# A change to a kernel

A Trainium2 kernel in Tile. Each change is traced through the code before it is run; then its result is given, and at the end why.

## The inputs

From the reference program:

~~~python
D_MODEL = 1024
BATCH = 1
SEQ = 1024
DEPTH = 1
GRID_W = 64
CTX_LEN = 256
HEAD_DIM = 64
ATTN_HEADS = 8
ATTN_KV_HEADS = 2
GQA_GROUP = ATTN_HEADS // ATTN_KV_HEADS
RET_HEADS = 8
ATTN_WIDTH = ATTN_HEADS * HEAD_DIM
KV_WIDTH = ATTN_KV_HEADS * HEAD_DIM
RET_WIDTH = RET_HEADS * HEAD_DIM
MIX_WIDTH = ATTN_WIDTH + RET_WIDTH
IN_PROJ_WIDTH = ATTN_WIDTH + 2 * KV_WIDTH + 4 * RET_WIDTH
SPLITS = (ATTN_WIDTH, ATTN_WIDTH + KV_WIDTH, ATTN_WIDTH + 2 * KV_WIDTH,
          ATTN_WIDTH + 2 * KV_WIDTH + RET_WIDTH, ATTN_WIDTH + 2 * KV_WIDTH + 2 * RET_WIDTH,
          ATTN_WIDTH + 2 * KV_WIDTH + 3 * RET_WIDTH)
FFN_HIDDEN = -(-8 * D_MODEL // (3 * 256)) * 256
N_MOD = 6
QBLOCK = 128
RET_CHUNK = 128
ROPE_BASE = 10000.0
ATTN_SCALE = HEAD_DIM ** -0.5
EPS = 1e-6
kernel_name = 'hybrid_gqa_retention_dit_block'
_drawn_inputs = setup_inputs
def setup_inputs(seed: int = 0) -> dict:
    key = jax.random.key(seed)
    ks = jax.random.split(key, 18)
    D = D_MODEL
    nrm = lambda k, shape: jax.random.normal(k, shape, jnp.float32)
    w = lambda k, shape, fan_in, g=1.0: nrm(k, shape) * (g * fan_in ** -0.5)
    gain = lambda k, shape: 1.0 + 0.05 * nrm(k, shape)
    gammas = 1.0 - 2.0 ** (-5.0 - jnp.arange(RET_HEADS, dtype=jnp.float32))
    base = jnp.log(-jnp.log(gammas))
    return {
        'x': nrm(ks[0], (BATCH, SEQ, D)),
        'c': nrm(ks[1], (BATCH, D)),
        'ctx': nrm(ks[2], (BATCH, CTX_LEN, D)),
        'c_ctx': nrm(ks[3], (D,)),
        'w_mod': w(ks[4], (DEPTH, D, N_MOD * D), D, 0.5),
        'b_mod': 0.02 * nrm(ks[5], (DEPTH, N_MOD * D)),
        'g_pre_mix': gain(ks[6], (DEPTH, D)),
        'g_post_mix': gain(ks[7], (DEPTH, D)),
        'g_pre_ffn': gain(ks[8], (DEPTH, D)),
        'g_post_ffn': gain(ks[9], (DEPTH, D)),
        'w_in': w(ks[10], (DEPTH, D, IN_PROJ_WIDTH), D),
        'q_norm_g': gain(ks[11], (DEPTH, HEAD_DIM)),
        'k_norm_g': gain(ks[12], (DEPTH, HEAD_DIM)),
        'ret_decay_fwd': base + 0.1 * nrm(ks[13], (DEPTH, RET_HEADS)),
        'ret_decay_bwd': base + 0.1 * nrm(ks[14], (DEPTH, RET_HEADS)),
        'w_out': w(ks[15], (DEPTH, MIX_WIDTH, D), MIX_WIDTH),
        'w_ffn_in': w(ks[16], (DEPTH, D, 2 * FFN_HIDDEN), D),
        'w_ffn_out': w(ks[17], (DEPTH, FFN_HIDDEN, D), FFN_HIDDEN),
    }
def setup_inputs(seed=0):
    import zlib
    import numpy as np
    out = dict(_drawn_inputs(seed))
    spreads = {}
    factors = {'g_post_mix': 3.746,
     'g_pre_ffn': 2.991,
     'g_post_ffn': 3.8,
     'q_norm_g': 8.0,
     'k_norm_g': 8.0}
    for name, (base, spread) in spreads.items():
        noise = np.random.default_rng([zlib.crc32(name.encode()), seed]).standard_normal(out[name].shape)
        drawn = base * np.exp(spread * noise) if base else spread * noise
        out[name] = __import__('jax').numpy.asarray(drawn.astype(out[name].dtype))
    for name, factor in factors.items():
        out[name] = (out[name] * factor).astype(out[name].dtype)
    return out
~~~

## The kernel

This version passes the check below. Parts that the changes do not touch are left out, as marked.

~~~python
import math
from contextlib import ExitStack
from itertools import chain, islice
import numpy as np
import concourse.bass as bass
import concourse.tile as tile
from concourse import mybir
from concourse._compat import with_exitstack
F32 = mybir.dt.float32
F32R = mybir.dt.float32r
AF = mybir.ActivationFunctionType
ALU = mybir.AluOpType
AX = mybir.AxisListType
PSUM = bass.MemoryType.PSUM
DRAM = bass.MemoryType.DRAM
P = 128
D = 1024
KT = D // P
N_LAT = 1024
N_CTX = 256
LT = N_LAT // P
CT = N_CTX // P
AT = LT + CT
HD = 64
HA = 8
KV = 2
HR = 8
NIN = 2816
# ... lines 29 to 38 stand in the diff
    cst[i, C_ID + i] = 1.0
    cst[i, C_SW + (i + HD) % P] = 1.0
    cst[:, C_POS + 0] = i + 1
    cst[:, C_POS + 1] = P - i
    cst[:, C_POS + 2] = P - 1 - i
    cst[:, C_POS + 3] = i
    cst[:, C_POS + 4:C_POS + 6] = 1.0
    cst[i[:4], C_S2 + i[:4] % 2] = 1.0
    return cst
# ... lines 48 to 55 stand in the diff
    col = np.broadcast_to(np.arange(GRID_W)[None, :], (rows, GRID_W)).reshape(-1).astype(np.float32)
    nf = HD // 4
    inv = np.power(np.float32(10000.0), (-np.arange(nf, dtype=np.float32) / np.float32(nf))).astype(np.float32)
    ang = np.concatenate([row[:, None] * inv, col[:, None] * inv], axis=-1).astype(np.float32)
    c, s = np.cos(ang), np.sin(ang)
    tab = np.concatenate([c, c, -s, s], axis=-1).astype(np.float32)
    return np.ascontiguousarray(tab.reshape(LT, P, 2 * HD).transpose(1, 0, 2))
def weave(*streams):
    live = [[g, n, 0] for g, n in streams]
    while live:
        s = min(live, key=lambda z: z[2] / z[1])
        try:
            next(s[0])
            s[2] += 1
        except StopIteration:
            live.remove(s)
class Later:
    def __init__(self):
        self.now, self.todo = 0, []
    def after(self, steps, fn, *args):
        self.todo.append((self.now + steps, fn, args))
    def step(self, n=1):
# ... lines 78 to 80 left out
        for _, fn, args in due:
            fn(*args)
@with_exitstack
def hybrid_block(ctx: ExitStack, tc, x, c, cx, c_ctx, w_mod, b_mod, g_pre_mix, g_post_mix,
# ... lines 85 to 87 left out
    V, S, G, T = nc.vector, nc.scalar, nc.gpsimd, nc.tensor
    def f(ap):
        return ap.bitcast(F32)
    def h3(ap):
        return ap.rearrange("p (h d) -> p h d", d=HD)
    def row(ap, n):
        return ap.rearrange("(o h) -> o h", o=1).broadcast_to([P, n])
    def split(hi, lo, src, hi_eng):
        if hi_eng is S:
            S.copy(out=hi, in_=src)
        else:
            hi_eng.tensor_copy(out=hi, in_=src)
        V.tensor_tensor(out=lo, in0=src, in1=f(hi), op=ALU.subtract)
    def mm3(acc, ah, al, bh, bl, first, last):
        T.matmul(acc, lhsT=ah, rhs=bh, start=first, stop=False)
        T.matmul(acc, lhsT=ah, rhs=bl, start=False, stop=False)
        T.matmul(acc, lhsT=al, rhs=bh, start=False, stop=last)
    dram = ctx.enter_context(tc.tile_pool(name="dram", bufs=1, space=DRAM))
    d_p = dram.tile([N_LAT + N_CTX, NIN], F32, name="d_p")
    d_r = dram.tile([N_LAT, 512], F32, name="d_r")
    d_x = dram.tile([N_LAT, D], F32, name="d_x")
    const = ctx.enter_context(tc.tile_pool(name="const", bufs=1))
    small = ctx.enter_context(tc.tile_pool(name="small", bufs=2))
    ident = const.tile([P, P], F32, name="ident")
    mhalf = const.tile([P, HA], F32, name="mhalf")
    V.memset(mhalf, -0.5)
    ab = const.tile([P, 2, KT], F32, name="ab")
    gate = [const.tile([P, D], F32, name=f"gate{i}") for i in range(2)]
    gp = ctx.enter_context(tc.tile_pool(name="gp", bufs=4))
    mT = {}
    kvs = ExitStack()
# ... lines 119 to 127 stand in the diff
    nc.scalar.dma_start(out=cst, in_=cst_d)
    V.tensor_copy(out=ident, in_=cst[:, C_ID:C_ID + P])
    sel = bc.tile([P, 2, P], F32R, name="sel")
    V.tensor_copy(out=sel, in_=cst[:, :2 * P].rearrange("p (a b) -> p a b", b=P))
    identr, SW = sel[:, 0, :], sel[:, 1, :]
    pos = cst[:, C_POS:C_POS + 6]
    ones2 = cst[:, C_POS + 4:C_POS + 6]
    onesf = bc.tile([P, P], F32, name="onesf")
    V.memset(onesf, 1.0)
    ps = ctx.enter_context(tc.tile_pool(name="ps", bufs=4, space=PSUM))
    ps1 = ExitStack()
    pp = ps1.enter_context(tc.tile_pool(name="pp1", bufs=4, space=PSUM))
    def sbank(dt=F32):
        return ps.tile([P, 512], dt, tag="s", name="sb")
    def rsqrt_mean(dst, ssq, n, w):
        V.tensor_scalar(out=ssq, in0=ssq, scalar1=1.0 / n, scalar2=EPS, op0=ALU.mult, op1=ALU.add)
        G.tensor_tensor(out=dst, in0=ssq, in1=mhalf[:, 0:w], op=ALU.pow)
    ph1 = ExitStack()
    hp = ph1.enter_context(tc.tile_pool(name="hp", bufs=1, side="right"))
    hT = [hp.tile([P, 2, KT, P], F32R, name=f"hT{t}") for t in range(AT)]
# ... lines 148 to 153 left out
    for r0, n, src in ((64, 8, c), (72, 8, c_ctx), (0, 48, b_mod), (48, 8, g_pre_mix), (56, 8, g_pre_ffn)):
        nc.sync.dma_start(out=vec_r[r0:r0 + n, :], in_=src.rearrange("(r p) -> r p", p=P))
    bk = sbank()
    T.transpose(out=bk[:, 0:80], in_=vec_r, identity=ident[:80, :80])
    vec = bc.tile([P, 80], F32, name="vec")
    V.tensor_copy(out=vec, in_=bk[:, 0:80])
    bmod = vec[:, 0:48]
    sc = bc.tile([P, KT, 2], F32, name="sc")
    sc4 = bc.tile([P, KT, 4], F32R, name="sc4")
    S.activation(out=sc, in_=vec[:, 64:80].rearrange("p (w k) -> p k w", w=2), func=AF.Silu)
    split(sc4[:, :, 0:2], sc4[:, :, 2:4], sc, V)
    wm_r = w_mod.rearrange("(k p) n -> p k n", p=P)
    a0 = bc.tile([P, KT, 2], F32, name="a0")
    b0 = bc.tile([P, KT, 2], F32, name="b0")
    def modulation(blk):
        mb = sbank()
        for k in range(0, KT, 2):
            wt = xp.tile([P, 2, 512], F32, tag="x", name="wm")
            nc.sync.dma_start(out=wt, in_=wm_r[:, k:k + 2, blk * 512:(blk + 1) * 512])
            for i in range(2):
                h = wp.tile([P, 512], F32R, tag="whi", name="wmh")
                l = wp.tile([P, 512], F32R, tag="wlo", name="wml")
                split(h, l, wt[:, i, :], S)
                T.matmul(mb[0:4, :], lhsT=sc4[:, k + i, :], rhs=h, start=(k + i == 0), stop=False)
                T.matmul(mb[0:4, :], lhsT=sc4[:, k + i, :], rhs=l, start=False, stop=(k + i == KT - 1))
        mr = hw.tile([4, 512], F32, tag="ht", name="mr")
        S.copy(out=mr, in_=mb[0:4, :])
        mt = sbank()
        for i in range(4):
            T.matmul(mt[:, 2 * i:2 * i + 2], lhsT=mr[:, i * P:(i + 1) * P], rhs=cst[0:4, C_S2:C_S2 + 2], start=True, stop=True)
        k0 = (blk % 2) * 4
        dst = (b0 if blk < 2 else a0)[:, k0:k0 + 4, :]
        V.tensor_tensor(out=dst, in0=mt[:, 0:8].rearrange("p (k w) -> p k w", w=2),
                        in1=bmod[:, blk * 4:blk * 4 + 4].unsqueeze(2).broadcast_to([P, 4, 2]), op=ALU.add)
        if blk >= 2:
            V.tensor_scalar(out=dst, in0=dst, scalar1=1.0, scalar2=None, op0=ALU.add)
            V.tensor_tensor(out=dst, in0=dst, in1=vec[:, 48 + k0:52 + k0].unsqueeze(2).broadcast_to([P, 4, 2]), op=ALU.mult)
# ... lines 191 to 194 left out
    def prep_norm(xn):
        jk = hw.tile([P, KT, P], F32, tag="ht", name="jk")
        ss = small.tile([P, 2], F32, tag="ss0", name="ss0")
        S.activation(out=jk.rearrange("p k n -> p (k n)"), in_=xn, func=AF.Square, accum_out=ss[:, 0:1])
        rsqrt_mean(ss[:, 1:2], ss[:, 0:1], D, 1)
        V.tensor_scalar(out=xn, in0=xn, scalar1=ss[:, 1:2], scalar2=None, op0=ALU.mult)
    def prep(t, xn):
        ht = hw.tile([P, KT, P], F32, tag="ht", name="ht")
        wi = 0 if t < LT else 1
        for b in range(2):
            tb = sbank()
            for i in range(4):
                k = b * 4 + i
                T.transpose(out=tb[:, i * P:(i + 1) * P], in_=xn[:, k * P:(k + 1) * P], identity=ident)
            for i in range(4):
                k = b * 4 + i
                S.activation(out=ht[:, k, :], in_=tb[:, i * P:(i + 1) * P], func=AF.Identity,
                             scale=a0[:, k, wi:wi + 1], bias=b0[:, k, wi:wi + 1])
        split(hT[t][:, 0], hT[t][:, 1], ht, V)
    rawp = None
    def load_group(c0, n):
        hi, lo = [], []
        for kt in range(KT):
            if rawp is not None:
                raw = rawp.tile([P, 512], F32, tag="raw", name="raw")
                nc.sync.dma_start(out=raw[:, :n], in_=w_in[kt * P:(kt + 1) * P, c0:c0 + n])
            elif kt % 2 == 0:
                two = xp.tile([P, 2, 512], F32, tag="x", name="raw2")
                nc.sync.dma_start(out=two, in_=w_in.rearrange("(k p) n -> p k n", p=P)[:, kt:kt + 2, c0:c0 + n])
# ... lines 224 to 228 left out
            split(h[:, :n], l[:, :n], raw[:, :n], S)
            hi.append(h)
            lo.append(l)
        return hi, lo
    def proj(t, w, s0, n):
        pb = pp.tile([P, 512], F32, tag="pb", name="pb")[:, 0:n]
        for kt in range(KT):
            mm3(pb, hT[t][:, 0, kt, :], hT[t][:, 1, kt, :], w[0][kt][:, s0:s0 + n], w[1][kt][:, s0:s0 + n],
                kt == 0, kt == KT - 1)
        return pb
    def rope_to(pool, dst, src, t, nh):
        t1 = pool.tile([P, 512], F32, tag="r1", name="r1", bufs=1)[:, :nh * HD].rearrange("p (h d) -> p h d", d=HD)
        t2 = pool.tile([P, 512], F32, tag="r2", name="r2", bufs=1)[:, :nh * HD].rearrange("p (h d) -> p h d", d=HD)
        cb = rope[:, t, 0:HD].unsqueeze(1).broadcast_to([P, nh, HD])
        V.tensor_tensor(out=t1, in0=src, in1=cb, op=ALU.mult)
        for hf in range(2):
            sb = rope[:, t, HD + hf * 32:HD + (hf + 1) * 32].unsqueeze(1).broadcast_to([P, nh, 32])
            V.tensor_tensor(out=t2[:, :, hf * 32:(hf + 1) * 32], in0=src[:, :, (1 - hf) * 32:(2 - hf) * 32], in1=sb, op=ALU.mult)
        G.tensor_tensor(out=dst, in0=t1, in1=t2, op=ALU.add)
    def head_rstd(src, nh):
        sq = wk1.tile([P, 512], F32, tag="sq", name="sq", bufs=2)[:, :nh * HD].rearrange("p (h d) -> p h d", d=HD)
        S.activation(out=sq, in_=src, func=AF.Square)
        ss = small.tile([P, HA], F32, tag="ss", name="ss")
        rs = small.tile([P, HA], F32, tag="rs", name="rs")
        V.tensor_reduce(out=ss[:, :nh], in_=sq, axis=AX.X, op=ALU.add)
        rsqrt_mean(rs[:, :nh], ss[:, :nh], HD, nh)
        return sq, rs
    def head_norm(dst, src, sr, gi, nh):
        sq, rs = sr
        V.tensor_tensor(out=sq, in0=src, in1=rs[:, :nh].unsqueeze(2).broadcast_to([P, nh, HD]), op=ALU.mult)
        G.tensor_tensor(out=dst, in0=sq, in1=gq[:, gi, :].unsqueeze(1).broadcast_to([P, nh, HD]), op=ALU.mult)
# ... lines 260 to 262 left out
        return stp.tile([P, 512], F32, tag="st", name="st", bufs=2)
    def group_a(t, w):
        pb = proj(t, w, 0, 512)
        st = stage()
        if t < LT:
            rope_to(stp, h3(st[:, 0:256]), h3(pb[:, 0:256]), t, 4)
            S.copy(out=st[:, 256:512], in_=pb[:, 256:512])
        else:
            S.copy(out=st, in_=pb)
        spill(t, st, 1536, 512)
    def group_b(t, w):
        st = stage()
        if t < LT:
            pb = proj(t, w, 0, 512)
            rope_to(stp, h3(st), h3(pb), t, 8)
            spill(t, st, 1024, 512)
        else:
            pb = proj(t, w, 256, 256)
            S.copy(out=st[:, 0:256], in_=pb)
            spill(t, st, 1280, 256)
    def group_c(t, w):
        pb = proj(t, w, 0, 512 if t < LT else 256)
        kb, vb = h3(pb[:, 0:128]), h3(pb[:, 128:256])
        if t < LT:
            st = stage()
# ... lines 288 to 300 stand in the diff
            kr_ = wk1.tile([P, KV, HD], F32, tag="kr", name="kr")
            rope_to(stp, kr_, kn, t, KV)
            kn = kr_
        ks = wk1.tile([P, KV, 3 * HD + 1], F32R, tag="ks", name="ks", bufs=2)
        S.copy(out=ks[:, :, 0:HD], in_=kn)
        S.copy(out=ks[:, :, HD:2 * HD], in_=kn)
        V.tensor_tensor(out=ks[:, :, 2 * HD:3 * HD], in0=kn, in1=f(ks[:, :, 0:HD]), op=ALU.subtract)
        V.tensor_copy(out=ks[:, :, 3 * HD:3 * HD + 1], in_=ones2.unsqueeze(2))
        late.after(1, keys, ks, kt_i)
    def keys(ks, kt_i):
        tb = sbank(F32R)
        for kv in range(KV):
            T.transpose(out=tb[:, kv * P:(kv + 1) * P], in_=ks[:, kv, 0:P], identity=identr)
            T.transpose(out=tb[:HD + 1, (2 + kv) * P:(3 + kv) * P], in_=ks[:, kv, P:P + HD + 1], identity=identr)
        tv = f(tb).rearrange("p (a k n) -> p a k n", a=2, n=P)
        S.copy(out=K1[:, :, kt_i * P:(kt_i + 1) * P], in_=tv[:, 0])
        V.tensor_copy(out=K2[:, :, kt_i * P:(kt_i + 1) * P], in_=tv[:HD + 1, 1])
    def group_d(t, w):
        pb = proj(t, w, 0, 512)
        late.after(1, queries, t, pb, head_rstd(h3(pb), HA))
    def queries(t, pb, sr):
        qn = sr[0]
        head_norm(qn, h3(pb), sr, 0, HA)
        st = stage()
        rope_to(stp, h3(st), qn, t, HA)
        spill(t, st, 0, 512)
    def group_e(t, w):
        n = 512 if t < LT else 256
        pb = proj(t, w, 0, n)
        st = stage()
        S.copy(out=st[:, 0:256], in_=pb[:, 0:256])
# ... lines 332 to 336 left out
        st = stage()
        S.activation(out=st[:, 0:256], in_=pb, func=AF.Silu)
        spill(t, st, 2560, 256)
    late = Later()
    def late_mods():
        for c0, kind in ((2048, 2), (3072, 0), (4096, 1), (5120, 3)):
            for blk in range(2):
                cc = c0 + blk * 512
                acc = wk1.tile([P, 512], F32, tag="macc", name="macc", bufs=2)
                for k in range(KT):
                    wt = wk1.tile([P, 512], F32, tag="wm2", name="wm2", bufs=3)
                    nc.sync.dma_start(out=wt, in_=wm_r[:, k, cc:cc + 512])
                    if k == 0:
                        V.tensor_scalar(out=acc, in0=wt, scalar1=sc[:, 0, 0:1], scalar2=None, op0=ALU.mult)
                    else:
                        V.scalar_tensor_tensor(out=acc, in0=wt, scalar=sc[:, k, 0:1], in1=acc, op0=ALU.mult, op1=ALU.add)
                    if k % 2:
                        yield
                late.after(1, late_mod_end, cc, kind, blk, acc)
    def late_mod_end(cc, kind, blk, acc):
        mb = sbank()
        if kind >= 2:
            nsl = slice(blk * 512, (blk + 1) * 512)
            gs = gate[kind - 2][:, nsl]
            nc.sync.dma_start(out=gs, in_=row(b_mod[cc:cc + 512], 512))
            gv = stage()
            nc.sync.dma_start(out=gv, in_=row((g_post_mix, g_post_ffn)[kind - 2][nsl], 512))
            T.matmul(mb, lhsT=onesf, rhs=acc, start=True, stop=True)
            V.tensor_tensor(out=gs, in0=mb, in1=gs, op=ALU.add)
            V.tensor_tensor(out=gs, in0=gs, in1=gv, op=ALU.mult)
        else:
            for i in range(4):
                T.matmul(mb[:, 2 * i:2 * i + 2], lhsT=acc[:, i * P:(i + 1) * P], rhs=ones2, start=True, stop=True)
            k0 = blk * 4
            dst = ab[:, 1 - kind, k0:k0 + 4]
            V.tensor_tensor(out=dst, in0=mb[:, 0:8].rearrange("p (k w) -> p k w", w=2)[:, :, 0],
                            in1=bmod[:, 24 + kind * 8 + k0:28 + kind * 8 + k0], op=ALU.add)
            if kind == 1:
                V.tensor_scalar(out=dst, in0=dst, scalar1=1.0, scalar2=None, op0=ALU.add)
                V.tensor_tensor(out=dst, in0=dst, in1=vec[:, 56 + k0:60 + k0], op=ALU.mult)
    def groups(todo):
        w = w_next = load_group(*todo[0][1:3])
        for g, (fn, c0, n, tiles) in enumerate(todo):
            for i, t in enumerate(tiles):
# ... lines 381 to 383 left out
                late.step()
# ... lines 385 to 388 left out
    decs = bc.tile([P, 2 * HR], F32, name="decs")
    nc.scalar.dma_start(out=decs[:, 0:HR], in_=row(dec_f, HR))
    nc.scalar.dma_start(out=decs[:, HR:2 * HR], in_=row(dec_b, HR))
    gq = bc.tile([P, 2, HD], F32, name="gq")
    nc.scalar.dma_start(out=gq[:, 0, :], in_=row(q_norm_g, HD))
    nc.scalar.dma_start(out=gq[:, 1, :], in_=row(k_norm_g, HD))
    rope = bc.tile([P, LT, 2 * HD], F32, name="rope")
    nc.scalar.dma_start(out=rope, in_=rope_d)
    V.tensor_scalar(out=gq[:, 0, :], in0=gq[:, 0, :], scalar1=float(HD ** -0.5), scalar2=None, op0=ALU.mult)
# ... lines 398 to 401 left out
    for t in range(-2, AT):
        if 2 <= t + 2 < AT:
            xs_.append(prep_load(t + 2))
            prep_norm(xs_[t + 2])
        if 0 <= t + 1 < AT:
            prep(t + 1, xs_[t + 1])
        if t >= 0:
            group_a(t, w)
    ph0.close()
    lg = bc.tile([P, 2 * HR], F32, name="lg")
    S.activation(out=lg, in_=decs, func=AF.Exp)
    V.tensor_scalar(out=lg, in0=lg, scalar1=-1.0, scalar2=None, op0=ALU.mult)
    dk = bc.tile([P, 2, 2 * HR], F32, name="dk")
    for w_ in range(2):
        for d in range(2):
            V.tensor_scalar(out=dk[:, w_].rearrange("p (h d) -> p h d", d=2)[:, :, d], in0=lg[:, d * HR:(d + 1) * HR],
# ... lines 418 to 427 stand in the diff
    ctx_first = list(range(LT, AT)) + list(range(LT))
    project = groups([(group_b, 1024, 512, range(AT)), (group_c, 512, 512, ctx_first), (group_d, 0, 512, range(LT)),
                      (group_e, 2048, 512, ctx_first), (group_f, 2560, 256, range(LT))])
    weave((islice(project, 28), 28), (late_mods(), 34))
    late.step(2)
# ... lines 433 to 445 stand in the diff
        S.copy(out=q3[:, :, HD:2 * HD], in_=qs)
        V.tensor_tensor(out=q3[:, :, 0:HD], in0=qs, in1=f(q3[:, :, HD:2 * HD]), op=ALU.subtract)
        yield
        yield
        t1 = falloc(h, [P, N_LAT], F32R, "t1", 4)
        t2 = falloc(h, [HD + 1, N_LAT], F32R, "t2", 4)
        fr[h] = (t1, t2)
        for b in range(2):
            tb = sbank(F32R)
            for i in range(4):
                T.transpose(out=tb[:, i * P:(i + 1) * P], in_=q3[:, b * 4 + i, 0:P], identity=identr)
            S.copy(out=t1[:, b * 512:(b + 1) * 512], in_=f(tb))
            yield
        mx = small.tile([P, LT, 4], F32, tag="mx", name="mx")
        nm = small.tile([P, LT], F32, tag="nm", name="nm")
        for t in range(LT):
            for j, (k0, n) in enumerate(((0, 512), (512, 512), (1024, 256))):
                sb = sbank()
                T.matmul(sb[:, :n], lhsT=t1[:, t * P:(t + 1) * P], rhs=K1[:, kv, k0:k0 + n], start=True, stop=True)
                V.tensor_reduce(out=mx[:, t, j:j + 1], in_=sb[:, :n], axis=AX.X, op=ALU.max)
            yield
        V.tensor_reduce(out=nm, in_=mx[:, :, 0:3], axis=AX.X, op=ALU.max, negate=True)
        V.tensor_copy(out=q3[:, :, 2 * HD:2 * HD + 1], in_=nm.unsqueeze(2))
        yield
        for b in range(2):
            tb = sbank(F32R)
            for i in range(4):
# ... lines 473 to 480 stand in the diff
    pq = ps2.enter_context(tc.tile_pool(name="pp2", bufs=2, space=PSUM))
    def bank(tag):
        return pq.tile([P, 512], F32, tag=tag, name=tag)
    ats = ExitStack()
    at = ats.enter_context(tc.tile_pool(name="at", bufs=2))
# ... lines 486 to 536 stand in the diff
        for i in range(4):
            T.matmul(rb[:, i * P:(i + 1) * P], lhsT=st["r"][:, 2 * i:2 * i + 2, :].rearrange("p a d -> p (a d)"), rhs=ident,
                     start=True, stop=True)
        if hf == 0:
            mT[r] = gp.tile([P, N_LAT], F32, tag="g", name="mT")
        V.tensor_tensor(out=mT[r][:, hf * 512:(hf + 1) * 512], in0=rb, in1=st["h"], op=ALU.mult)
    def attention():
# ... lines 544 to 563 stand in the diff
        csl = lambda c0: slice(c0 + r * P, c0 + (r + 1) * P)
        qn = rt.tile([P, LT, P], F32, tag="rq", name="rq")
        kn = rt.tile([P, AT, P], F32, tag="rk", name="rk")
        vn = rt.tile([P, AT, P], F32, tag="rv", name="rv")
        gn = rt.tile([P, LT, P], F32, tag="rg", name="rg")
        for tl, c0, n in ((kn, 1280, AT), (vn, 1792, AT), (qn, 768, LT), (gn, 2304, LT)):
# ... lines 570 to 580 stand in the diff
            G.tensor_tensor(out=tf[:, 0, :], in0=tf[:, 0, :], in1=dcs[:, C_MF:C_MF + P], op=ALU.mult)
            G.tensor_tensor(out=tf[:, 1, :], in0=tf[:, 1, :], in1=dcs[:, C_MB:C_MB + P], op=ALU.mult)
# ... lines 583 to 603 stand in the diff
                S.copy(out=U[HD:P, LT + 1 - t], in_=h3(ub[HD:P, 0:P]))
            yield
        if r == 0:
# ... lines 607 to 618 stand in the diff
            for j in range(2):
                V.scalar_tensor_tensor(out=ss[:, i, j, :], in0=ss[:, i - 1, j, :] if i else U[:, 0, j, :],
                                       scalar=cd[:, 2 * r + j:2 * r + j + 1], in1=U[:, i + 1, j, :], op0=ALU.mult, op1=ALU.add)
            if i % 2:
                yield
        St = rt.tile([P, LT, 2, HD], F32, tag="St", name="St")
        S.copy(out=St[0:HD], in_=ss[0:HD])
        for t in range(LT):
# ... lines 627 to 667 stand in the diff
        mu = rt.tile([P, nst], F32, tag="mu", name="mu")
        vr = rt.tile([P, nst], F32, tag="vr", name="vr")
        rs = rt.tile([P, nst], F32, tag="rsg", name="rsg")
        V.tensor_reduce(out=mu, in_=o4, axis=AX.X, op=ALU.add)
        V.tensor_scalar(out=mu, in0=mu, scalar1=1.0 / HD, scalar2=None, op0=ALU.mult)
        V.tensor_tensor(out=o4, in0=o4, in1=mu.unsqueeze(2).broadcast_to([P, nst, HD]), op=ALU.subtract)
        yield
        sq = rt.tile([P, nst, HD], F32, tag="kT", name="gsq")
        S.activation(out=sq, in_=o4, func=AF.Square)
        V.tensor_reduce(out=vr, in_=sq, axis=AX.X, op=ALU.add)
        V.tensor_scalar(out=vr, in0=vr, scalar1=1.0 / HD, scalar2=EPS, op0=ALU.mult, op1=ALU.add)
        for k in range(2):
            G.tensor_tensor(out=rs[:, k * 8:(k + 1) * 8], in0=vr[:, k * 8:(k + 1) * 8], in1=mhalf, op=ALU.pow)
        yield
        V.tensor_tensor(out=o4, in0=o4, in1=rs.unsqueeze(2).broadcast_to([P, nst, HD]), op=ALU.mult)
# ... lines 683 to 692 stand in the diff
    for _ in retained:
        pass
    rts.close()
    wos = ExitStack()
    wop = wos.enter_context(tc.tile_pool(name="wop", bufs=1, side="right"))
    wrp = ExitStack()
    wr = wrp.enter_context(tc.tile_pool(name="wr", bufs=2, side="right"))
    wo = []
    def load_w_out():
        for kt in range(KT):
            h = wop.tile([P, D], F32R, name=f"woh{kt}")
            l = wop.tile([P, D], F32R, name=f"wol{kt}")
            for n in range(2):
                nsl = slice(n * 512, (n + 1) * 512)
                raw = wr.tile([P, 512], F32, tag="raw", name="raw")
                nc.sync.dma_start(out=raw, in_=w_out[kt * P:(kt + 1) * P, nsl])
                split(h[:, nsl], l[:, nsl], raw, V)
                yield
            wo.append((h, l))
    weave((islice(attend, N_AT), N_AT), (load_w_out(), 17))
    wrp.close()
    for _ in attend:
# ... lines 715 to 720 left out
    def pbank(w=1):
        return p3.tile([P, 512], F32, tag="pb", name="pb3") if w else sbank()
    ffs = ExitStack()
    hf_p = ffs.enter_context(tc.tile_pool(name="hfp", bufs=1))
    hfT = [hf_p.tile([P, 2, N_LAT], F32R, name=f"hfT{k}") for k in range(KT)]
# ... lines 726 to 729 left out
    wk3 = ph3.enter_context(tc.tile_pool(name="wk3", bufs=2))
    rTs, mixed = {}, {}
    def mix_in(t):
        tsl = slice(t * P, (t + 1) * P)
        rn = wk3.tile([P, 512], F32, tag="rn", name="rn", bufs=1)
        nc.sync.dma_start(out=rn, in_=d_r[tsl, :])
        tb = sbank()
        for i in range(4):
            T.transpose(out=tb[:, i * P:(i + 1) * P], in_=rn[:, i * P:(i + 1) * P], identity=ident)
        rT = rTs[t] = wk3.tile([P, 2, KT, P], F32R, tag="rT", name="rT")
        for k in range(4):
            split(rT[:, 0, k], rT[:, 1, k], mT[k][:, tsl], V)
        split(rT[:, 0, 4:8], rT[:, 1, 4:8], tb.rearrange("p (k n) -> p k n", n=P), S)
    def mix_out(t):
        rT = rTs.pop(t)
        pbs = mixed[t] = [pbank(1), pbank(1)]
        for n in range(2):
            nsl = slice(n * 512, (n + 1) * 512)
            for kt in range(KT):
                mm3(pbs[n], rT[:, 0, kt, :], rT[:, 1, kt, :], wo[kt][0][:, nsl], wo[kt][1][:, nsl], kt == 0, kt == KT - 1)
    def after_mix(t):
        pbs = mixed.pop(t)
        tsl = slice(t * P, (t + 1) * P)
        xt = wk3.tile([P, D], F32, tag="xt", name="xt", bufs=2)
        nc.sync.dma_start(out=xt, in_=x[tsl, :])
# ... lines 755 to 759 left out
        V.tensor_tensor(out=ss[:, 0:1], in0=sq2[:, 0:1], in1=sq2[:, 1:2], op=ALU.add)
        rsqrt_mean(ss[:, 1:2], ss[:, 0:1], D, 1)
        for n in range(2):
            nsl = slice(n * 512, (n + 1) * 512)
            V.scalar_tensor_tensor(out=mx[:, nsl], in0=pbs[n], scalar=ss[:, 1:2], in1=gate[0][:, nsl], op0=ALU.mult, op1=ALU.mult)
        V.tensor_tensor(out=xt, in0=xt, in1=mx, op=ALU.add)
        nc.sync.dma_start(out=d_x[tsl, :], in_=xt)
        s4 = small.tile([P, 2], F32, tag="s4", name="s4")
        S.activation(out=mx, in_=xt, func=AF.Square, accum_out=s4[:, 0:1])
        rsqrt_mean(s4[:, 1:2], s4[:, 0:1], D, 1)
        V.tensor_scalar(out=mx, in0=xt, scalar1=s4[:, 1:2], scalar2=None, op0=ALU.mult)
        for b in range(2):
            tb = sbank()
            for i in range(4):
                kt = b * 4 + i
                T.transpose(out=tb[:, i * P:(i + 1) * P], in_=mx[:, kt * P:(kt + 1) * P], identity=ident)
            for i in range(4):
                kt = b * 4 + i
                ht = wk3.tile([P, P], F32, tag="ht", name="ht", bufs=4)
                S.activation(out=ht, in_=tb[:, i * P:(i + 1) * P], func=AF.Identity,
                             scale=ab[:, 0, kt:kt + 1], bias=ab[:, 1, kt:kt + 1])
                split(hfT[kt][:, 0, tsl], hfT[kt][:, 1, tsl], ht, V)
    w1_v = w_ffn_in.rearrange("(k p) n -> p k n", p=P)
    def load_w1(pool, j):
        ws = []
        for g in range(2):
# ... lines 786 to 789 left out
            split(hl[:, 0], hl[:, 1], raw, S)
            ws.append(hl)
        return ws
    def ffn_in(ws, j, hf):
        sl_ = slice(hf * 512, (hf + 1) * 512)
        pbs = []
        for g in range(2):
            pb = pbank()
            for kt in range(KT):
                mm3(pb, ws[g][:, 0, kt, :], ws[g][:, 1, kt, :], hfT[kt][:, 0, sl_], hfT[kt][:, 1, sl_], kt == 0, kt == KT - 1)
            pbs.append(pb)
        S.activation(out=act[j][:, sl_], in_=pbs[0], func=AF.Silu)
        V.tensor_tensor(out=act[j][:, sl_], in0=pbs[1], in1=act[j][:, sl_], op=ALU.mult)
# ... lines 803 to 821 left out
    act = [acp.tile([P, N_LAT], F32, name=f"act{j}") for j in range(HT)]
    S.copy(out=act[0][:, 0:512], in_=early)
    ws = w1_0
    for j in range(HT):
        if j + 1 < HT:
            w_next = load_w1(w1p if j % 2 else w1q, j + 1)
        for hf in range(2):
            if j or hf:
                ffn_in(ws, j, hf)
# ... lines 831 to 836 left out
    yp = ph5.enter_context(tc.tile_pool(name="yp", bufs=1))
    y0 = yp.tile([P, LT, 512], F32, name="y0")
    sqy = yp.tile([P, LT, 2], F32, name="sqy")
    def ffn_out_in(n, t0, t1, j):
        nsl, w = slice(n * 512, (n + 1) * 512), (t1 - t0) * P
        if (n, j) == (0, 0):
            raw = gp.tile([P, 512], F32, tag="g", name="raw0")
            hl = gp.tile([P, 2, 512], F32R, tag="g", name="w20")
            a2 = [gp.tile([P, N_LAT], F32R, tag="g", name="a20") for _ in range(2)]
        else:
            raw = w2p.tile([P, 512], F32, tag="raw", name="raw")
            hl = w2p.tile([P, 2, 512], F32R, tag="hl", name="w2")
            a2 = [w2p.tile([P, N_LAT], F32R, tag=tg, name=tg) for tg in ("ah", "al")]
        nc.sync.dma_start(out=raw, in_=w_ffn_out[j * P:(j + 1) * P, nsl])
        split(hl[:, 0], hl[:, 1], raw, S)
        split(a2[0][:, 0:w], a2[1][:, 0:w], act[j][:, t0 * P:t1 * P], V)
        return hl, a2
    def ffn_out(blocks):
        ready = [ffn_out_in(*blocks[0][0:3], 0)]
        for b, (n, t0, t1, end) in enumerate(blocks):
            pbs = [pbank(t % 2) for t in range(t0, t1)]
            for j in range(HT):
                hl, a2 = ready.pop(0)
                if j + 1 < HT:
                    ready.append(ffn_out_in(n, t0, t1, j + 1))
# ... lines 862 to 874 left out
        S.activation(out=jk, in_=y0[:, t, :], func=AF.Square, accum_out=sqy[:, t, 0:1])
        G.tensor_tensor(out=y0[:, t, :], in0=y0[:, t, :], in1=gate[1][:, 0:512], op=ALU.mult)
    def second_half(t, pb):
        tsl = slice(t * P, (t + 1) * P)
        xt = yp.tile([P, D], F32, tag="xt", name="xt", bufs=3)
        nc.sync.dma_start(out=xt, in_=d_x[tsl, :])
        jk = yp.tile([P, 512], F32, tag="jk", name="jk", bufs=2)
        S.activation(out=jk, in_=pb, func=AF.Square, accum_out=sqy[:, t, 1:2])
        yg = yp.tile([P, 512], F32, tag="yg", name="yg", bufs=2)
        V.tensor_tensor(out=yg, in0=pb, in1=gate[1][:, 512:D], op=ALU.mult)
        ss = small.tile([P, 2], F32, tag="ss5", name="ss5")
        V.tensor_tensor(out=ss[:, 0:1], in0=sqy[:, t, 0:1], in1=sqy[:, t, 1:2], op=ALU.add)
        rsqrt_mean(ss[:, 1:2], ss[:, 0:1], D, 1)
        ot = yp.tile([P, D], F32, tag="ot", name="ot", bufs=2)
        V.scalar_tensor_tensor(out=ot[:, 0:512], in0=y0[:, t, :], scalar=ss[:, 1:2], in1=xt[:, 0:512], op0=ALU.mult, op1=ALU.add)
        V.scalar_tensor_tensor(out=ot[:, 512:D], in0=yg, scalar=ss[:, 1:2], in1=xt[:, 512:D], op0=ALU.mult, op1=ALU.add)
# ... lines 891 to 901 left out
def kernel(**inputs):
# ... lines 903 to 910 left out
    for name, a in host.items():
        arrays[f"in_{name}"] = a
        args.append(nc.dram_tensor(f"in_{name}", a.shape, mybir.dt.from_np(a.dtype), kind="ExternalInput").ap())
    args.append(nc.dram_tensor("out_0", (N_LAT, D), F32, kind="ExternalOutput").ap())
# ... lines 915 to 918 left out
~~~

## The check

Each version is built for the chip and then run in the instruction-level simulator with its race detector on. The run must end, and the outputs must be finite and agree with the reference within bounds. A version can fail by a data race, a semaphore race, a deadlock, NaN or inf, wrong values, a read of memory that it has not written, or a refusal by the build. The simulator fills memory that was never written with NaN and refuses most reads of bytes that still belong to an earlier tile. Tile gives a tile its slot at its first write; tiles of one tag take their slots in the order in which the code first writes them, while other ready work may be reordered; a deadlock over slots is found when the kernel is built.

## Change 1, to the kernel above

~~~diff
--- before.py
+++ after.py
@@ -29,10 +29,9 @@
 HID = 2816
 HT = HID // P
 EPS = 1e-6
-WHOLE = (4, 8)
 GRID_W = 64
 C_ID, C_SW, C_POS, C_S2, C_N = 0, 128, 256, 262, 264
-C_DF, C_DB, C_MF, C_MB = 0, 128, 256, 384
+C_DF, C_DB, C_MF, C_MB, C_PR = 0, 128, 256, 384, 512
 def shape_constants():
     cst = np.zeros((P, C_N), np.float32)
     i = np.arange(P)
@@ -48,8 +47,9 @@
 def decay_constants():
     i = np.arange(P)
     diff = (i[None, :] - i[:, None]).astype(np.float32)
+    rows = np.broadcast_to(np.concatenate([i + 1, P - i]), (P, 2 * P))
     return np.concatenate([np.maximum(diff, 0), np.maximum(-diff, 0), (diff >= 0) * np.float32(HD ** -0.5),
-                           (diff <= 0) * np.float32(HD ** -0.5)], axis=1).astype(np.float32)
+                           (diff <= 0) * np.float32(HD ** -0.5), rows], axis=1).astype(np.float32)
 def rope_constants():
     rows = N_LAT // GRID_W
     row = np.broadcast_to(np.arange(rows)[:, None], (rows, GRID_W)).reshape(-1).astype(np.float32)
@@ -119,9 +119,7 @@
     kvp = kvs.enter_context(tc.tile_pool(name="kvp", bufs=1))
     K1 = kvp.tile([P, KV, AT * P], F32R, name="K1")
     K2 = kvp.tile([HD + 1, KV, AT * P], F32R, name="K2")
-    VV = [kvp.tile([P, KV, 3 * HD], F32 if k in WHOLE else F32R, name=f"VV{k}") for k in range(AT)]
-    for k in WHOLE:
-        V.memset(VV[k], 0.0)
+    VV = [kvp.tile([P, KV, HD], F32, name=f"VV{k}") for k in range(AT)]
     bcs = ExitStack()
     bc = bcs.enter_context(tc.tile_pool(name="bc", bufs=1, side="right"))
     cst = bc.tile([P, C_N], F32, name="cst")
@@ -288,13 +286,7 @@
             rope_to(stp, h3(st[:, 0:256]), h3(pb[:, 256:512]), t, 4)
             spill(t, st, 768, 256)
         kt_i = t + CT if t < LT else t - LT
-        vt = VV[kt_i]
-        if kt_i in WHOLE:
-            S.copy(out=vt[:, :, HD:2 * HD], in_=vb)
-        else:
-            S.copy(out=vt[:, :, 0:HD], in_=vb)
-            S.copy(out=vt[:, :, 2 * HD:3 * HD], in_=vb)
-            V.tensor_tensor(out=vt[:, :, HD:2 * HD], in0=vb, in1=f(vt[:, :, 0:HD]), op=ALU.subtract)
+        S.copy(out=VV[kt_i], in_=vb)
         kn = wk1.tile([P, KV, HD], F32, tag="kn", name="kn")
         head_norm(kn, kb, head_rstd(kb, KV), 1, KV)
         if t < LT:
@@ -418,10 +410,16 @@
                             scalar1=pos[:, 2 * w_ + d:2 * w_ + d + 1], scalar2=None, op0=ALU.mult)
     S.activation(out=dk, in_=dk, func=AF.Exp)
     V.tensor_scalar(out=dk[:, 1, :], in0=dk[:, 1, :], scalar1=float(HD ** -0.5), scalar2=None, op0=ALU.mult)
+    lgd = bc.tile([P, HR], F32, name="lgd")
     cd = bc.tile([P, HR], F32, name="cd")
     for d in range(2):
-        S.activation(out=cd[d * HD:(d + 1) * HD, :], in_=lg[d * HD:(d + 1) * HD, d * HR:(d + 1) * HR],
-                     func=AF.Exp, scale=float(P))
+        V.tensor_copy(out=lgd[d * HD:(d + 1) * HD, :], in_=lg[d * HD:(d + 1) * HD, d * HR:(d + 1) * HR])
+    S.activation(out=cd, in_=lgd, func=AF.Exp, scale=float(P))
+    lgq = bc.tile([P, 4, 2], F32, name="lgq")
+    for j in range(2):
+        for d in range(2):
+            V.tensor_copy(out=lgq[j * HD:(j + 1) * HD, :, d],
+                          in_=lg[j * HD:(j + 1) * HD, d * HR:(d + 1) * HR].rearrange("p (r j) -> p r j", j=2)[:, :, j])
     rawp = ph1.enter_context(tc.tile_pool(name="rawp", bufs=4))
     wks = ExitStack()
     wk1 = wks.enter_context(tc.tile_pool(name="wk1", bufs=1))
@@ -433,13 +431,15 @@
     wks.close()
     qs2, fr = {}, {}
     def falloc(first, shape, dt, tag, bufs):
+        if first == 1:
+            return kvp.tile(shape, dt, name=f"{tag}b")
         if first == 0:
             return gp.tile(shape, dt, tag="g", name=tag)
         return atf.tile(shape, dt, tag=tag, name=tag, bufs=bufs)
     def front(h):
         kv = h // 4
         if h % 2 == 0:
-            qs2[h // 2] = falloc(h // 2, [P, LT, P], F32, "qs", 1)
+            qs2[h // 2] = falloc(h, [P, LT, P], F32, "qs", 1)
             nc.sync.dma_start(out=qs2[h // 2], in_=d_p[0:N_LAT, h * HD:(h + 2) * HD].rearrange("(t p) n -> p t n", p=P))
         q3 = falloc(h, [P, LT, 2 * HD + 2], F32R, "q3", 2)
         qs = qs2[h // 2][:, :, (h % 2) * HD:(h % 2 + 1) * HD]
@@ -473,8 +473,9 @@
                 T.transpose(out=tb[:HD + 1, i * P:(i + 1) * P], in_=q3[:, b * 4 + i, HD:2 * HD + 1], identity=identr)
             S.copy(out=t2[:, b * 512:(b + 1) * 512], in_=f(tb[:HD + 1]))
             yield
-    N_FR, N_RT, N_AT = 15, 39, 40
-    weave((project, 18), (front(0), N_FR))
+    N_FR = 15
+    SKEW, V_ADDS, Q_ENG = 5, (2, 4, 6, 8), (V, G)
+    weave((project, 18), (chain(front(0), front(1)), 2 * N_FR))
     ph1.close()
     ps1.close()
     ps2 = ExitStack()
@@ -486,51 +487,36 @@
     atf = ats.enter_context(tc.tile_pool(name="atf", bufs=2))
     rts = ExitStack()
     rt = rts.enter_context(tc.tile_pool(name="rt", bufs=1, side="right"))
-    def score(h, hf, kt, acc, prev):
-        kv, ksl, qsl = h // 4, slice(kt * P, (kt + 1) * P), slice(hf * 512, (hf + 1) * 512)
+    def score(h, hf, kt, p):
+        ksl, qsl = slice(kt * P, (kt + 1) * P), slice(hf * 512, (hf + 1) * 512)
         t1, t2 = fr[h]
         sb = sbank()
-        T.matmul(sb, lhsT=K1[:, kv, ksl], rhs=t1[:, qsl], start=True, stop=False)
-        T.matmul(sb, lhsT=K2[:, kv, ksl], rhs=t2[:, qsl], start=False, stop=True)
-        p = at.tile([P, 512], F32, tag="p", name="p", bufs=5)
-        S.activation(out=p, in_=sb, func=AF.Exp)
-        if kt in WHOLE:
-            ph = pl = None
-        else:
-            ph = at.tile([P, 512], F32R, tag="ph", name="ph", bufs=4)
-            pl = at.tile([P, 512], F32R, tag="pl", name="pl", bufs=4)
-            split(ph, pl, p, V if h >= 6 and kt % 2 else S)
-        if kt:
-            eng = V if kt == 8 or (h >= 6 and kt == 4) else G
-            eng.tensor_tensor(out=acc, in0=prev if kt == 1 else acc, in1=p, op=ALU.add)
-        return p, ph, pl
-    def weigh(h, kt, p, ph, pl, st):
+        T.matmul(sb, lhsT=K1[:, h // 4, ksl], rhs=t1[:, qsl], start=True, stop=False)
+        T.matmul(sb, lhsT=K2[:, h // 4, ksl], rhs=t2[:, qsl], start=False, stop=True)
+        S.activation(out=p[:, :, h % 2, :], in_=sb.rearrange("p (i n) -> p i n", n=P), func=AF.Exp)
+    def weigh(r, kt, p, st):
         if kt == 0:
             st["o"] = bank("o")
-        w0 = HD if h % 2 else 0
-        if kt in WHOLE:
-            T.matmul(st["o"], lhsT=VV[kt][:, h // 4, HD - w0:HD - w0 + P], rhs=p, start=False, stop=False)
-        else:
-            vt = VV[kt][:, h // 4, w0:w0 + P]
-            T.matmul(st["o"], lhsT=vt, rhs=ph, start=(kt == 0), stop=False)
-            T.matmul(st["o"], lhsT=vt, rhs=pl, start=False, stop=(kt == AT - 1))
+        def one(j):
+            return T.matmul(st["o"][j * HD:(j + 1) * HD, :], lhsT=VV[kt][:, r // 2, :], rhs=p[:, :, j, :],
+                            start=(kt == 0), stop=(kt == AT - 1))
+        second = one(1)
+        with tc.issue_after(second.ins):
+            one(0)
         if kt == AT - 1:
-            own, other = slice(w0, w0 + HD), slice(HD - w0, P - w0)
-            S.copy(out=st["x"][other, :], in_=st["o"][other, :])
-            S.copy(out=st["h"][own, :], in_=st["o"][own, :])
+            S.copy(out=st["h"], in_=st["o"])
     def sums(st):
         zb = sbank()
         for i in range(4):
-            for j, a in enumerate(st["a"]):
+            for j in range(2):
                 cc = (i * 2 + j) * 2
-                T.matmul(zb[:, cc:cc + 2], lhsT=a[:, i * P:(i + 1) * P], rhs=ones2, start=True, stop=True)
+                for w in range(2):
+                    T.matmul(zb[w * HD:(w + 1) * HD, cc:cc + 2], lhsT=st["a"][:, i, j, w * HD:(w + 1) * HD], rhs=ones2,
+                             start=True, stop=True)
         rz = at.tile([P, 16], F32, tag="rz", name="rz", bufs=1)
         V.reciprocal(out=rz, in_=zb[:, 0:16])
         rw = at.tile([P, 8, HD], F32, tag="rw", name="rw", bufs=1)
         S.copy(out=rw, in_=rz.rearrange("p (a b) -> p a b", b=2)[:, :, 0:1].broadcast_to([P, 8, HD]))
-        xb = sbank()
-        T.matmul(xb, lhsT=SW, rhs=st["x"], start=True, stop=True)
-        V.tensor_tensor(out=st["h"], in0=xb, in1=st["h"], op=ALU.add)
         st["r"] = rw
     def normalise(r, hf, st):
         rb = sbank()
@@ -544,20 +530,25 @@
         late = Later()
         for r in range(4):
             for hf in range(2):
-                st = {"a": [], "x": at.tile([P, 512], F32R, tag="xt", name="xt", bufs=1),
+                st = {"a": at.tile([P, 4, 2, P], F32, tag="acc", name="acc"),
                       "h": at.tile([P, 512], F32, tag="oh", name="oh")}
-                for j in range(2):
-                    st["a"].append(at.tile([P, 512], F32, tag="acc", name="acc", bufs=3))
-                    p = None
-                    for kt in range(AT):
-                        p, ph, pl = score(2 * r + j, hf, kt, st["a"][j], p)
-                        late.after(2, weigh, 2 * r + j, kt, p, ph, pl, st)
-                        if j and kt == AT - 1:
-                            late.after(5, sums, st)
-                            late.after(8, normalise, r, hf, st)
+                prev = None
+                for kt in range(AT):
+                    p = at.tile([P, 4, 2, P], F32, tag="p", name="p", bufs=4)
+                    for j in range(2):
+                        score(2 * r + j, hf, kt, p)
+                        if j:
+                            if kt:
+                                eng = V if kt in V_ADDS else G
+                                eng.tensor_tensor(out=st["a"], in0=prev if kt == 1 else st["a"], in1=p, op=ALU.add)
+                            prev = p
+                            late.after(SKEW, weigh, r, kt, p, st)
+                            if kt == AT - 1:
+                                late.after(SKEW + 3, sums, st)
+                                late.after(SKEW + 6, normalise, r, hf, st)
                         late.step()
                         yield
-        for _ in range(9):
+        for _ in range(SKEW + 8):
             late.step()
             yield
     def ret_load(r):
@@ -570,11 +561,14 @@
             nc.sync.dma_start(out=tl, in_=d_p[0:n * P, csl(c0)].rearrange("(t p) n -> p t n", p=P))
         return qn, kn, vn, gn
     rin = {}
-    dcs = rt.tile([P, 4 * P], F32, name="dcs")
+    dcs = rt.tile([P, 6 * P], F32, name="dcs")
     nc.sync.dma_start(out=dcs, in_=dec_d)
     DT = rt.tile([P, HR, P], F32, name="DT")
+    QD = rt.tile([P, 4, 2, P], F32, name="QD")
     def decay_matrices():
         for h in range(HR):
+            r_, d = h // 2, h % 2
+            S.activation(out=QD[:, r_, d, :], in_=dcs[:, C_PR + d * P:C_PR + (d + 1) * P], func=AF.Exp, scale=lgq[:, r_, d:d + 1])
             tf = rt.tile([P, 2, P], F32, tag="im", name="dtt", bufs=2)
             S.activation(out=tf[:, 0, :], in_=dcs[:, C_DF:C_DF + P], func=AF.Exp, scale=lg[:, h:h + 1])
             S.activation(out=tf[:, 1, :], in_=dcs[:, C_DB:C_DB + P], func=AF.Exp, scale=lg[:, HR + h:HR + h + 1])
@@ -583,21 +577,22 @@
             G.tensor_tensor(out=DT[:, h, :], in0=tf[:, 0, :], in1=tf[:, 1, :], op=ALU.add)
     def retain(r):
         qn, kn, vn, gn = ret_load(r)
-        def decayed(src, t, w):
+        def decayed(t):
             y = rt.tile([P, 2, 2, HD], F32, tag="qk2", name="qk2", bufs=3)
-            G.tensor_tensor(out=y, in0=h3(src[:, t, :]).unsqueeze(2).broadcast_to([P, 2, 2, HD]),
-                            in1=dk[:, w, 4 * r:4 * r + 4].rearrange("p (j d) -> p j d", d=2).unsqueeze(3).broadcast_to([P, 2, 2, HD]),
+            G.tensor_tensor(out=y, in0=h3(kn[:, t, :]).unsqueeze(2).broadcast_to([P, 2, 2, HD]),
+                            in1=dk[:, 1, 4 * r:4 * r + 4].rearrange("p (j d) -> p j d", d=2).unsqueeze(3).broadcast_to([P, 2, 2, HD]),
                             op=ALU.mult)
             return y
         U = rt.tile([P, LT + 1, 2, HD], F32, tag="U", name="U")
-        k2 = [decayed(kn, 0, 1)]
+        k2 = [decayed(0)]
         for t in range(AT):
             if t + 1 < AT:
-                k2.append(decayed(kn, t + 1, 1))
+                k2.append(decayed(t + 1))
             ub = bank("r")
             for j in range(2):
-                T.matmul(ub[:, j * HD:(j + 1) * HD], lhsT=k2[t][:, j].rearrange("p a d -> p (a d)"),
-                         rhs=vn[:, t, j * HD:(j + 1) * HD], start=True, stop=True)
+                for d in range(2):
+                    T.matmul(ub[d * HD:(d + 1) * HD, j * HD:(j + 1) * HD], lhsT=k2[t][:, j, d, :],
+                             rhs=vn[:, t, j * HD:(j + 1) * HD], start=True, stop=True)
             if t != LT - 1:
                 S.copy(out=U[0:HD, t + 2 if t < LT else t - LT], in_=h3(ub[0:HD, 0:P]))
             if t:
@@ -607,12 +602,21 @@
             decay_matrices()
         qT = rt.tile([P, N_LAT], F32, tag="qT", name="qT")
         kT = rt.tile([P, N_LAT], F32, tag="kT", name="kT")
-        for nat, tr in ((qn, qT), (kn, kT)):
+        q2T = rt.tile([P, 2, N_LAT], F32, tag="q2T", name="q2T")
+        for nat, tr in ((kn, kT), (qn, qT)):
             for b in range(2):
                 tb = bank("r")
+                bsl = slice(b * 512, (b + 1) * 512)
                 for i in range(4):
                     T.transpose(out=tb[:, i * P:(i + 1) * P], in_=nat[:, b * 4 + i, :], identity=ident)
-                S.copy(out=tr[:, b * 512:(b + 1) * 512], in_=tb)
+                S.copy(out=tr[:, bsl], in_=tb)
+                if nat is qn:
+                    for j in range(2):
+                        jsl = slice(j * HD, (j + 1) * HD)
+                        for d in range(2):
+                            Q_ENG[d].tensor_tensor(out=q2T[d * HD:(d + 1) * HD, j, bsl].rearrange("p (t n) -> p t n", n=P),
+                                            in0=qT[jsl, bsl].rearrange("p (t n) -> p t n", n=P),
+                                            in1=QD[jsl, r, d, :].unsqueeze(1).broadcast_to([HD, 4, P]), op=ALU.mult)
                 yield
         ss = rt.tile([P, LT, 2, HD], F32, tag="ro", name="ss")
         for i in range(LT):
@@ -627,41 +631,37 @@
             S.copy(out=St[HD:P, t], in_=ss[HD:P, LT - 1 - t])
         yield
         o = rt.tile([P, LT, 2, HD], F32, tag="ro", name="ro")
-        def inner(t, q2):
+        def inner(t):
             tsl = slice(t * P, (t + 1) * P)
             ibs = [bank("r") for _ in range(2)]
             for j in range(2):
                 hsl = slice(j * HD, (j + 1) * HD)
                 T.matmul(ibs[j][:, 0:P], lhsT=kT[hsl, tsl], rhs=qT[hsl, tsl], start=True, stop=True)
-            q2b = sbank()
-            for j in range(2):
-                T.transpose(out=q2b[:, j * P:(j + 1) * P], in_=q2[:, j].rearrange("p a d -> p (a d)"), identity=ident)
-            q2T = rt.tile([P, 2, P], F32, tag="q2T", name="q2T", bufs=2)
-            S.copy(out=q2T, in_=q2b[:, 0:2 * P].rearrange("p (a n) -> p a n", n=P))
             im = rt.tile([P, 2, P], F32, tag="im", name="im", bufs=2)
             for j in range(2):
                 V.tensor_tensor(out=im[:, j, :], in0=ibs[j][:, 0:P], in1=DT[:, 2 * r + j, :], op=ALU.mult)
-            return q2T, im
-        def outer(t, q2T, im):
+            return im
+        def outer(t, im):
             ob = sbank()
             for j in range(2):
                 esl = slice(j * HD, (j + 1) * HD)
-                T.matmul(ob[:, esl], lhsT=im[:, j, :], rhs=vn[:, t, esl], start=True, stop=False)
-                T.matmul(ob[:, esl], lhsT=q2T[:, j, :], rhs=St[:, t, j, :], start=False, stop=True)
+                for w in range(2):
+                    wsl = slice(w * HD, (w + 1) * HD)
+                    T.matmul(ob[wsl, esl], lhsT=im[:, j, wsl], rhs=vn[:, t, esl], start=True, stop=False)
+                for w in range(2):
+                    T.matmul(ob[w * HD:(w + 1) * HD, esl], lhsT=q2T[:, j, t * P + w * HD:t * P + (w + 1) * HD], rhs=St[:, t, j, :],
+                             start=False, stop=True)
             S.copy(out=o[:, t], in_=h3(ob[:, 0:P]))
-        q2 = [decayed(qn, 0, 0)]
         prev = None
         for t in range(LT):
-            if t + 1 < LT:
-                q2.append(decayed(qn, t + 1, 0))
-            cur = inner(t, q2[t])
+            cur = inner(t)
             yield
             if t:
-                outer(t - 1, *prev)
+                outer(t - 1, prev)
                 yield
             prev = cur
         yield
-        outer(LT - 1, *prev)
+        outer(LT - 1, prev)
         yield
         o4 = o.rearrange("p t j e -> p (t j) e")
         nst = LT * 2
@@ -683,10 +683,10 @@
         G.tensor_tensor(out=gn, in0=o.rearrange("p t j e -> p t (j e)"), in1=gn, op=ALU.mult)
         nc.sync.dma_start(out=d_r[:, r * P:(r + 1) * P].rearrange("(t p) n -> p t n", p=P), in_=gn)
         yield
-    N_FR, N_RT, N_AT = 13, 38, 42
+    N_FR, N_RT, N_AT = 13, 38, 40
     attend = attention()
     retained = chain(*(retain(r) for r in range(4)))
-    for n, fronts in ((9, [1]), (N_AT - 9, [2, 3]), (N_AT, [4, 5]), (N_AT, [6, 7])):
+    for n, fronts in ((N_AT, [2, 3]), (N_AT, [4, 5]), (N_AT, [6, 7])):
         n_r = n * 4 * N_RT // (3 * N_AT) + 1
         weave((islice(attend, n), n), (chain(*(front(h) for h in fronts)), len(fronts) * N_FR + 1),
               (islice(retained, n_r), n_r))
~~~

### Trace

1. The hunks, in order.
- Constants: `WHOLE` goes; `C_PR` = 512 is added; `decay_constants` gains 256 columns (768 in all).
- `VV`: ten F32 tiles [128, 2, 64]; the memsets and the split copies go.
- `lgd`, `lgq` are new in `bc`; `cd` becomes one activation.
- `falloc`: head 1 goes to `kvp` (`q3b`, `t1b`, `t2b`); `qs` is keyed by `h`. `front(1)` moves into the projection weave.
- `score`/`weigh`/`sums`: both heads share a `p` tile [128, 4, 2, 128]; column-half matmuls; `issue_after`; the `SW` exchange and `xt` go.
- `attention`: `p` bufs 4, `acc` bufs 2, `SKEW` 5.
- `retain`: `QD` and a whole-length `q2T`; halved matmuls into `ub` and `ob`.
- Schedule: `N_AT` 40, three weaves.

2. Is everything named `WHOLE`, `"x"` or `ph` gone from its users? `score`, `weigh`, `group_c`, `sums` and the weave list are all rewritten. `SW` remains defined and merely unused. `V_ADDS`, `Q_ENG` and `SKEW` are bound before the generators run. Closed.

3. `VV`: `S.copy(out=VV[kt_i], in_=vb)` writes [128, 2, 64] from `h3(pb[:, 128:256])`, also [128, 2, 64]. `group_c` runs over ten tiles, so `kt_i` takes 2..9 and 0..1, and every tile is filled before attention. The reader takes `VV[kt][:, r // 2, :]`; old heads used `h // 4`, and h = 2r + j gives r // 2. Equal.

4. Decay values. `lg[:, d*8 + h]`, viewed `(r j)`, picks h = 2r + j, and `lgq[j*64:(j+1)*64, :, d]` is written for all four j, d pairs, so every byte is set. `lgd` covers both partition halves. In `dcs`, columns 512 + d·128 hold i+1 for d = 0 and 128−i for d = 1; the last ends at 768 = 6·P. The old factor was `dk[:, 0]` from `pos` columns 0 and 1, the same i+1 and 128−i, without the HD scale. `decay_matrices` loops h = 0..7, so `(h // 2, h % 2)` covers all of `QD`, and it runs at r = 0 ahead of the products that read it. The values agree.

5. `q2T`: output partitions d·64, inputs at j·64. Both SBUF inputs, `qT[jsl]` and `QD[jsl]`, start in the same quadrant, so the Vector hang condition of the Trainium skill (VectorE: DVE Perf Modes) needs different quadrants and is not met. Inputs and output start at 0 or 64, with 64 rows. For d = 1 the engine is GpSimd with j = 0: rows 0–63 in, 64–127 out. Is that legal? The Trainium skill says cores serve their own sixteen partitions in ordinary work and does not state a rule on differing start partitions of input and output. This remains a residual doubt. Rows d·64 + e of `q2T[:, j]` match the old transpose of `(a d)` and the rows of `St`, which has forward in 0–63 and backward in 64–127.

6. Accumulation flags in `outer`. For j = 0: w = 0 start on rows 0–63, w = 1 start on rows 64–127, then both accumulate; j = 1 follows. Does w = 1's start clear w = 0's bits? The skill page on PSUM gives the zero region as the bank times the written 32-partition quadrants: 0–1 against 2–3, disjoint. j = 1's start clears j = 0's bits only after j = 0's group has ended in issue order; the data stay. `ub` and `zb` are single matmuls with start and stop, so nothing accumulates. All these operands have K = 128, one row tile, so two row tiles never meet in a bank; column tiles may share one. Closed by the rows named.

7. `weigh`: `one(1)` starts rows 64–127 at kt = 0, `one(0)` rows 0–63; each accumulates kt = 0..9 in its own quadrants of one `o` bank, and stop falls at kt = 9. `issue_after(second.ins)` makes an edge from the earlier traced matmul to the later on the same queue, so no cycle. The moving operand `p[:, :, j, :]` is [128, 4, 128], strided, against an output [64, 512]: 512 elements each, one bank. Whether the builder wants equal rank is not printed. Order i·128 + n equals the query order that `score` wrote from `sb`. Both operands are F32.

8. Slots of `p`. Steps per kt are two. `weigh` for kt is queued at its second step and runs when five steps are counted, after the second score of kt + 2. Trip 0: p0, p1, p2 written, `weigh(0)`, then p3; p4 takes p0's slot, its reads (`weigh(0)`, and `prev` in the kt = 1 add) all earlier. Middle trip, p7 takes p3 after `weigh(3)`, which ran in trip 5. Across the half boundary the next half's kt = 0 and 1 take the slots of kt = 6 and 7, weighed in trips 8 and 9; its kt = 2 takes the slot of kt = 8, whose `weigh` fell at the end of its kt = 0. No wait points forward. `acc` with two slots: `sums` runs 8 counts after the last score, long before the half after next. `oh` and `rz`/`rw` follow the same distance; `normalise` at 11 precedes the next `sums`. The tail of 13 steps covers 11.

9. `sums`: columns cc = 2(2i + j), rows w·64 taken from `st["a"][:, i, j, w*64:...]`; `rw` index 2i + j, and `normalise` takes `2i:2i+2`, giving output rows j·64 + d. `st["h"]` holds head j in those rows, so the denominators match without the exchange.

10. Fronts. `front(1)` reads `qs2[0]`, made by `front(0)`; chained, so it exists. gp's four slots hold qs, q3, t1, t2; `mT[0]` takes qs, free after both fronts; `mT[3]` takes t2 after head 0's scores. Heads 2..5 fill four t1/t2 slots; heads 6, 7 reuse 2, 3 during r = 2, after r = 1's scores. Each r has 40 yields, matching `N_AT` 40, so fronts 2, 3 finish before r = 1.

11. Space during attention, bytes per partition: const 8800; small about 768; gp 16384; kvp 10240 + 10240 + 5120 + 12352 = 37952; bc 8192; at 16384 + 8192 + 4096 + 64 + 2048 = 30784; atf 4096 + 8320 + 16384 + 16384 = 45184; rt 64192 (dcs 3072, DT and QD 8192, im 2048, inputs 18432, qk2 3072, U 4608, qT and kT 8192, q2T 8192, ro and St 8192, statistics 192). Sum 212256, against about 208 KiB = 212992 in the SBUF page. It fits by 736 bytes, though `small` and `bc` may hold a tile in the omitted lines. During projection, kvp grows by 2112 and bc by 64; the weight pool's size is in omitted lines, so that total cannot be formed.

12. PSUM banks: `s` 4, `o` 2, `r` 2, eight in all. `inner` takes two `r` banks, both freed by the `im` products; the dropped `q2b` only lowers `s` pressure. Closed.

13. Weighing. No wrong value, unwritten read or slot cycle was found. What remains is refusal: tight space, the partition-shifting GpSimd product, and the strided moving operand. The riskiest new access is the pair of half-bank accumulations in `weigh`, closed by `st["o"][j * HD:(j + 1) * HD, :]`, which puts the two starts in separate quadrants. The forecast is a pass, with a build refusal the likeliest alternative.

Verdict before the run: it passes the check (chance of passing: 80 in 100).

### Result

The version passed the check.

## Why change 1 passed

A near version read memory that it had not written, or went out of bounds:

~~~text
RuntimeError: Attempt to read data for sbuf tensor t2_4264 (id: 700) accessed memory that's potentially conflicting with
  - ht_1002 (line 200, id: 212)
~~~

From that version to this one (the hunks that bear on the fault; 7 others are left out):

~~~diff
--- before.py
+++ after.py
@@ -527,12 +531,17 @@
         for r in range(4):
             for hf in range(2):
-                st = {"a": [at.tile([P, 512], F32, tag="acc", name="acc", bufs=4) for _ in range(2)],
+                st = {"a": at.tile([P, 4, 2, P], F32, tag="acc", name="acc"),
                       "h": at.tile([P, 512], F32, tag="oh", name="oh")}
-                last = [None, None]
+                prev = None
                 for kt in range(AT):
+                    p = at.tile([P, 4, 2, P], F32, tag="p", name="p", bufs=4)
                     for j in range(2):
-                        last[j] = score(2 * r + j, hf, kt, st["a"][j], last[j])
+                        score(2 * r + j, hf, kt, p)
                         if j:
-                            late.after(SKEW, weigh, r, kt, list(last), st)
+                            if kt:
+                                eng = V if kt in V_ADDS else G
+                                eng.tensor_tensor(out=st["a"], in0=prev if kt == 1 else st["a"], in1=p, op=ALU.add)
+                            prev = p
+                            late.after(SKEW, weigh, r, kt, p, st)
                             if kt == AT - 1:
                                 late.after(SKEW + 3, sums, st)
@@ -674,5 +684,5 @@
         nc.sync.dma_start(out=d_r[:, r * P:(r + 1) * P].rearrange("(t p) n -> p t n", p=P), in_=gn)
         yield
-    N_FR, N_RT, N_AT = 13, 38, 42
+    N_FR, N_RT, N_AT = 13, 38, 40
     attend = attention()
     retained = chain(*(retain(r) for r in range(4)))
~~~

The place most easily broken is the boundary between head pairs. Attention now alternates `score(2 * r + j, hf, kt, p)`, so head 3 is first scored in the second step of r = 1. `N_FR, N_RT, N_AT = 13, 38, 40` keeps that right. One r takes 2 × 10 × 2 = 40 yields, so the first window ends with r = 0, and `weave` drains its fronts before returning.

The near version had 42 there, and also alternated heads. `front` yields 2 + 2 + 8 + 1 + 2 = 15 times, yet two fronts are paced as 2 × 13 + 1 = 27. Before attention step 42, `weave` has made 27 front calls: all 15 of head 2 and 12 of head 3, just past the maxima. `t1` and `fr[3]` exist, but no `t2` of head 3 is written. Step 42 scores head 3 and traces `rhs=t2[:, qsl]`. The message fits: a read of `t2_4264` meets bytes of `ht_1002`. It names no head, so head 3 is likely.

The first kernel also let windows add up to 42, but its heads ran in turn: steps 41 and 42 scored only head 2, already finished. The rule comes from the code's order: a read must be traced after its write. The check refuses most reads of bytes that still belong to an earlier tile.

On a chip. No chip run of this version is shown, and a pass in the simulator leaves that open.

The trace in hindsight. Step 10 decided it: "Each r has 40 yields, matching `N_AT` 40, so fronts 2, 3 finish before r = 1" is the line that the near version breaks. It left out that a front makes 15 yields against a pacing of 13, and that `weave` drains the rest. Step 13 put the greatest risk in `weigh` instead.

Step 11 has one false entry: it prices `gp` at 4 × 4096 = 16384 bytes, but `q3` of head 0, [128, 8, 130] in four bytes, takes a slot of tag `g`, and slots are sized to the largest tile of the tag, so `gp` holds 4 × 4160 = 16640. The listed entries do add to 212256; corrected, the sum is 212512 and the spare is not 736, with `small` at 768 a guess, and it still fits; step 8 rested on the left-out body of `Later.step`. The result settles for the build and simulator the doubts on partition-shifted `Q_ENG` products, the strided moving operand and space.

To carry over. When a change alternates heads that ran one after another, recount, from the yields and `weave` weights, the first step that scores each head against the step where its `front` has written `t2`.
